# A change to a kernel

A Trainium2 kernel in raw Bass. Each change is traced through the code before it is run; then its result is given, and at the end why.

## The inputs

From the reference program:

~~~python
D_MODEL = 2048
BATCH = 1
SEQ = 256
DEPTH = 1
HEAD_DIM = 128
NSA_HEADS = 8
NSA_KV_HEADS = 2
CMP_LEN = 32
CMP_STRIDE = 16
CMP_HIDDEN = 2 * HEAD_DIM
SEL_BLOCK = 64
SEL_TOP_N = 16
NSA_WINDOW = 512
NSA_Q_CHUNK = 64
SWA_HEADS = 8
SWA_KV_HEADS = 2
SWA_WINDOW = 128
MOBA_HEADS = 8
MOBA_KV_HEADS = 2
MOBA_BLOCK = 256
MOBA_TOP_K = 3
MOBA_Q_CHUNK = 16
BAND_BLOCK = 128
N_BUCKETS = 32
BUCKET_MAX_DIST = 128
TOTAL_HEADS = NSA_HEADS + SWA_HEADS + MOBA_HEADS
N_BRANCHES = 3
MIX_WIDTH = NSA_HEADS * HEAD_DIM
D_FF = 4 * D_MODEL
RMS_EPS = 1e-6
NEG_INF = -1e30
FORCE_SCORE = 1e30
TINY = 1e-30
SPLIT_POINTS = tuple(int(v) for v in np.cumsum(SPLIT_SIZES)[:-1])
D_IN = sum(SPLIT_SIZES)
MEM_LEN = 256
EPS = 1e-6
POOL_WINDOWS = (2, 4, 8, 16)
POOL_GROUP_DIM = D_MODEL // 8
POOL_DIM = POOL_GROUP_DIM * len(POOL_WINDOWS)
HGRN_DK = 128
HGRN_DV = 128
HGRN_HEADS = D_MODEL // 256
HGRN_DIM = HGRN_HEADS * HGRN_DK
MIX_DIM = POOL_DIM + HGRN_DIM
IN_DIM = POOL_DIM + 4 * HGRN_DIM
def setup_inputs(seed=0):
    out = dict(first_inputs(seed))
    for name, value in second_inputs(seed + 1).items():
        if name != "x":
            out[name + "_2"] = value
    return out
def setup_inputs(seed=0):
    import zlib
    import numpy as np
    out = dict(_drawn_inputs(seed))
    spreads = {}
    factors = {'cmp_pos': 2.849,
     'swa_sinks': 8.0,
     'norm_mix': 7.232,
     'pool_scale_2': 3.863,
     'hgrn_norm_2': 8.0,
     'norm_xattn_2': 6.613,
     'norm_mem_2': 4.675,
     'norm_final_2': 7.973,
     'norm_mlp': 3.277,
     'norm_ffn_2': 8.0}
    for name, (base, spread) in spreads.items():
        noise = np.random.default_rng([zlib.crc32(name.encode()), seed]).standard_normal(out[name].shape)
        drawn = base * np.exp(spread * noise) if base else spread * noise
        out[name] = jnp.asarray(drawn.astype(out[name].dtype))
    for name, factor in factors.items():
        out[name] = (out[name] * factor).astype(out[name].dtype)
    return out
~~~

## The kernel

This version passes the check below. Parts that the changes do not touch are left out, as marked.

~~~python
from contextlib import ExitStack, contextmanager
import itertools
import math
import numpy as np
import concourse.bass as bass
from concourse import mybir
from concourse.alu_op_type import AluOpType as ALU
F32 = mybir.dt.float32
F32R = mybir.dt.float32r
U32 = mybir.dt.uint32
I32 = mybir.dt.int32
ACT = mybir.ActivationFunctionType
AX = mybir.AxisListType
ENG = mybir.EngineType
P = 128
D = 2048
S = 256
NH = S // P
DK = D // P
# ... lines 20 to 29 left out
N_EXP = 16
HALF = P // 2
# ... lines 32 to 36 left out
class Count:
    loop = None
    def __init__(self, ctx, nc, name, start=1):
        self.h, self.name, self.n, self.used = ctx.enter_context(nc.semaphore(name)), name, start, 0
        if start:
            nc.gpsimd.sem_inc(self.h, start)
    def now(self):
        if Count.loop and Count.loop[1].get(self.name):
            it, per = Count.loop
            return it * per[self.name] + (self.n + self.used)
        return self.n + self.used
    def inc(self, instruction, by=1):
        instruction.then_inc(self.h, by)
        if Count.loop:
            assert self.name in Count.loop[1], self.name
            self.used += by
        else:
            self.n += by
        return self.now()
class Slots:
    def __init__(self, low, high):
        self.parts = low, high
    def __getitem__(self, key):
        p, k, n = key
        if isinstance(k, slice):
            part = k.start // DK
# ... lines 63 to 65 left out
def build(nc, a, out):
    ctx = ExitStack()
    with ctx:
        def sb(name, shape, dt=F32):
            return ctx.enter_context(nc.sbuf_tensor(name, shape, dt))
# ... lines 71 to 75 left out
        pe, act, dve, pool, sp = nc.tensor, nc.scalar, nc.vector, nc.gpsimd, nc.sync
# ... lines 77 to 79 left out
        X = sb("X", [P, NH, D])
        Y = sb("Y", [P, NH * D])
        IDENT = sb("IDENT", [P, P])
# ... lines 83 to 86 left out
        SMALL = sb("SMALL", [P, 512])
# ... lines 88 to 96 left out
        PS = ctx.enter_context(nc.psum_tensor("PS", [P, 8, 512], F32))
# ... lines 98 to 111 left out
        lo_done = ctx.enter_context(nc.semaphore("lo_done"))
# ... lines 113 to 115 left out
        st = [count(f"st{i}") for i in range(2)]
        s_stage = count("s_stage")
        sw = [count(f"sw{i}", 0) for i in range(3)]
        s_act = count("s_act")
        s_dve = count("s_dve")
# ... lines 121 to 138 left out
        def A(i):
            return s_act.inc(i)
        def V(i):
            return s_dve.inc(i)
# ... lines 143 to 145 left out
        def stream_load(plan, beside):
            b = 0
            for passes, tiles in plan:
                def body(it, base, n=2 * len(tiles)):
                    for k, (w, index) in enumerate(tiles):
# ... lines 151 to 154 left out
                        if first - RAW_SLOTS in plain:
                            sp.wait_ge(pe_done, first - RAW_SLOTS + 2 + HL_SLOTS)
                        else:
                            sp.wait_ge(lo_done, it * n + (RAW_SLOTS + splits(first - RAW_SLOTS + 2)))
                        src = w[bass.ds(index(it), 1)].rearrange("t p n -> p (t n)")
                        sp.dma_start(RAW[:, slot:slot + 2, :].rearrange("p s n -> p (s n)"), src).then_inc(raw_in[slot // 2], 16)
# ... lines 161 to 168 left out
        def stream_experts(plan, ring):
            b = experts
            for passes, tiles in plan:
                n = 2 * len(tiles)
                assert n % WIDE_SLOTS == 0
                for it in range(passes):
                    for k, (w, index) in enumerate(tiles):
                        slot = (b - experts) % WIDE_SLOTS
                        if b - experts < RAW_SLOTS:
                            sp.wait_ge(lo_done, splits(b) + 2)
                        elif b - experts == RAW_SLOTS:
                            sp.wait_ge(pe_done, experts + HL_SLOTS)
                        elif b - experts == OWN_SLOTS:
                            sp.wait_ge(s_pe.h, state["routed"])
                        elif b - experts >= WIDE_SLOTS:
                            sp.wait_ge(lo_done, splits(b) + 2 + RAW_SLOTS - WIDE_SLOTS)
                        src = w[index(it)]
                        sp.dma_start(ring(slot, 2), src).then_inc(wide_in[slot // 2], 16)
# ... lines 187 to 198 left out
        def split(b, it=0, per=0):
# ... lines 200 to 205 left out
            act.activation(r["hi"][:, hl, :], r["raw"](k), ACT.Copy).then_inc(hi_done, 1)
            dve.wait_ge(hi_done, it * per + (splits(b) + 1))
            dve.tensor_tensor(r["lo"][:, hl, :], r["raw"](k), r["hi"][:, hl, :].bitcast(F32), ALU.subtract).then_inc(lo_done, 1)
        class Stage:
# ... lines 210 to 217 left out
            def gemm(self, blocks, kt0, pair, cols=W512, m=P, lhs=None, hooks={}, ready=None, part=None, x=(XH, XL)):
# ... lines 219 to 222 left out
                for j in range(blocks):
                    b = self.base + self.k
                    split(b + lead, self.it, self.per)
                    pe.wait_ge(lo_done, self.it * self.per + (splits(b) + 1 + RAW_SLOTS))
# ... lines 227 to 301 left out
        def scale(q, src, r):
# ... lines 303 to 306 left out
        def rstd(sums, out_, v, n, width):
            dve.tensor_scalar(v, sums, 1.0 / n, EPS, ALU.mult, ALU.add)
            dve.drain()
            rsqrt(out_, v, width)
        def rsqrt(out_, v, width):
# ... lines 312 to 314 left out
            dve.wait_ge(s_act.h, t)
# ... lines 316 to 324 left out
        R1ST, R2ND = SMALL[:, 468:470], SMALL[:, 470:472]
        def square_sums(src, ready=None):
            ss = SMALL[:, 464:466]
            t = V(dve.drain())
# ... lines 329 to 335 left out
            dve.wait_ge(s_act.h, t)
            rstd(ss, R1ST, SMALL[:, 466:468], D, 2)
            act.wait_ge(s_dve.h, V(dve.drain()))
        SUMS = SMALL[:, 448:464].rearrange("p (w h c) -> p w h c", w=2, h=2)
        def column_sums(c, squares=None, ready=None):
            cols = slice(c * 512, (c + 1) * 512)
            if ready is None:
                t = V(dve.drain())
            if c == 0:
                act.activation(SMALL[:, 500:501], IDENT[:, 0:1], ACT.Sqrt)
            if c == 0 and squares is None:
                act.wait_ge(s_lo.h, s_lo.now())
            if ready is None:
                act.wait_ge(s_dve.h, t)
            else:
                act.wait_ge(*ready)
            act.drain()
            for h in range(NH):
                o = PS[:, 6 + h, :] if squares is None else squares[:, h, :]
                ins = act.activation(o, X[:, h, cols], ACT.Square, accum_out=SUMS[:, 0, h, c:c + 1])
            A(ins)
        def factors_of_x(twice=False, for_act=True):
            n = 4 if twice else 2
            ss, v = SMALL[:, 464:464 + n], SMALL[:, 472:472 + n]
            dve.wait_ge(s_act.h, s_act.now())
            dve.tensor_reduce(ss, SMALL[:, 448:448 + 4 * n].rearrange("p (w c) -> p w c", c=4), AX.X, ALU.add)
            dve.drain()
            dve.tensor_scalar(v[:, 0:2], ss[:, 0:2], 1.0 / D, EPS, ALU.mult, ALU.add)
            dve.drain()
            if twice:
                dve.reciprocal(v[:, 2:4], v[:, 0:2])
                dve.drain()
                dve.tensor_tensor(v[:, 2:4], v[:, 2:4], ss[:, 2:4], ALU.mult)
                dve.drain()
                dve.tensor_scalar(v[:, 2:4], v[:, 2:4], 1.0 / D, EPS, ALU.mult, ALU.add)
                dve.drain()
            rsqrt(SMALL[:, 468:468 + n], v, n)
            if twice:
                dve.tensor_tensor(R2ND, R2ND, R1ST, ALU.mult)
            t = V(dve.drain())
            if for_act:
                act.wait_ge(s_dve.h, t)
        def pe_after_both():
            pe.wait_ge(s_dve.h, s_dve.now())
            pe.wait_ge(s_act.h, s_act.now())
        STAGE = work("stage", 0, 2048, 2)
        def store(pair, ready, slot, dst, func=ACT.Copy, r=None):
            act.wait_ge(pe_done, ready)
            act.wait_ge(st[slot].h, st[slot].now())
# ... lines 385 to 411 left out
        def fence():
            marks = [A(act.drain()), V(dve.drain()), T(pe.drain())]
# ... lines 414 to 420 left out
        dve.sem_inc(lo_done, RAW_SLOTS)
        pe.sem_inc(pe_done, HL_SLOTS)
        def input_rows(c):
            t = slice(c * 512, (c + 1) * 512)
            sp.dma_start(X[:, :, t], a["x"][0].rearrange("(h p) n -> p h n", p=P)[:, :, t]).then_inc(x_in[c], 16)
# ... lines 426 to 456 left out
        def gate_weights():
            act.wait_ge(sw[2].h, sw[2].now())
            t = A(act.activation(SWH[:, :], SW, ACT.Copy))
            dve.wait_ge(s_act.h, t)
# ... lines 461 to 482 left out
        def gate_unit(pair, hooks, base=0, it=None):
# ... lines 484 to 506 left out
        def compress_in(w):
# ... lines 508 to 528 left out
            xc_done[w] = V(dve.drain())
# ... lines 530 to 555 left out
        def compress_products(s, w, part):
            bank = 2 + 2 * w
# ... lines 558 to 569 left out
            if part:
                act.wait_ge(pe_done, s.base + s.k + HL_SLOTS)
# ... lines 572 to 586 left out
        def compress_out(w):
            pe.wait_ge(s_act.h, s_act.now())
# ... lines 589 to 611 left out
        def cmp_bias():
# ... lines 613 to 619 left out
            V(dve.drain())
# ... lines 621 to 623 left out
        def cmp_q(g):
            pe.wait_ge(ld[1].h, ld[1].now())
            pe.wait_ge(s_act.h, s_act.now())
# ... lines 627 to 634 left out
        def cmp_logits():
            pe.wait_ge(s_act.h, s_act.now())
# ... lines 637 to 651 left out
        def cmp_softmax():
            act.wait_ge(s_dve.h, s_dve.now())
            t = A(act.activation(CL, CL, ACT.Exp))
            dve.wait_ge(s_act.h, t)
# ... lines 656 to 712 left out
        def attend(n):
# ... lines 714 to 720 left out
            def transposes():
                if nsa:
                    pe.wait_ge(a_nsa.h, 128)
                    pe.wait_ge(s_act.h, state["ready"][0])
# ... lines 725 to 890 left out
        for it in range(2):
            s = Stage()
            for cc in range(2):
# ... lines 894 to 898 left out
                for m in range(3):
# ... lines 900 to 914 left out
                    merged[c] = s_dve.h, V(dve.drain())
# ... lines 916 to 949 left out
        def hidden_T(t):
            pe.wait_ge(s_act.h, t)
# ... lines 952 to 956 left out
        FG = work("fg", 8192, 2048)
# ... lines 958 to 976 left out
        squares = work("squares", 0, 2048).rearrange("p (w h n) -> p w h n", w=2, h=2)
# ... lines 978 to 1046 left out
        def pool_mean(c):
# ... lines 1048 to 1054 left out
            pe.wait_ge(s_act.h, s_act.now())
# ... lines 1056 to 1059 left out
        def pool_mix(c):
            pe.wait_ge(s_act.h, s_act.now())
# ... lines 1062 to 1067 left out
            dve.wait_ge(m_mixH.h, m_mixH.inc(act.activation(XH[:, 16 + c, :], PS[:, 6 + c % 2, 0:S], ACT.Copy, scale=PSC[:, c:c + 1])))
# ... lines 1069 to 1073 left out
        def first_load():
            act.wait_ge(s_pe.h, pool_read)
            for i in range(2):
                act.wait_ge(st[i].h, st[i].now())
# ... lines 1078 to 1100 left out
        V(dve.drain())
        levels = [32, 16, 8, 4, 2, 1, 0, 64, 128]
        q_gates = ld[1].now()
        for g in range(2):
# ... lines 1105 to 1124 left out
            def forget():
                dve.wait_ge(s_act.h, s_act.now())
# ... lines 1127 to 1134 left out
            def log_sum():
                act.wait_ge(s_dve.h, s_dve.now())
                dve.wait_ge(s_act.h, A(act.activation(EE[0], AA, ACT.Ln)))
# ... lines 1138 to 1143 left out
                V(dve.drain())
            def blocks_of(H, *v):
                return [x.rearrange("p (b n) -> p b n", n=2 * H) for x in v]
            def exponents(n):
# ... lines 1148 to 1160 left out
                act.wait_ge(s_dve.h, V(dve.tensor_tensor(ev_[:, :, 0:H], ref, av[:, :, 0:H], ALU.subtract)))
                A(act.activation(e, e, ACT.Exp))
            exp_done = {}
            def factors(n):
# ... lines 1165 to 1168 left out
                dve.wait_ge(s_act.h, exp_done[n])
                dve.tensor_tensor(ev_[:, :, H:2 * H], ev_[:, :, H:2 * H], qv[:, :, H:2 * H], ALU.mult)
                exp_done[n, "f"] = V(dve.tensor_tensor(ev_[:, :, 0:H], ev_[:, :, 0:H], kv[:, :, 0:H], ALU.mult))
            def products(n):
                H = levels[n]
                lft, rgt = (EE[n % 2], EE[n % 2]) if H else (KK, QQ)
                if H:
                    pe.wait_ge(s_dve.h, exp_done[n, "f"])
                b = 4 if n % 2 == 0 else 6
                if n >= 2:
                    pe.wait_ge(s_dve.h, exp_done[n - 2, "m"])
                if H == 128:
                    for i in range(4):
                        mm = pe.matmul(PS[:, b, i * P:(i + 1) * P], lft[:, i * S:i * S + P], rgt[:, i * S + P:(i + 1) * S],
                                       start=True, stop=True)
                else:
                    for i in range(4):
                        for h in range(NH):
                            c = slice(i * S + h * P, i * S + h * P + P)
                            mm = pe.matmul(PS[:, b + h, i * P:(i + 1) * P], lft[:, c], rgt[:, c], start=True, stop=True)
                exp_done[n, "p"] = T(mm)
            def masked(n):
# ... lines 1191 to 1193 left out
                if H == 128:
                    exp_done[n, "m"] = V(dve.tensor_copy(SC[:, :, P:2 * P], PS[:, b, :].rearrange("p (i n) -> p i n", i=4)))
                    return
                mk = MASK[:, {64: 0, 32: 1, 16: 2, 8: 3, 4: 4, 2: 5, 1: 6, 0: 7}[H], :].bitcast(U32).unsqueeze(1).to_broadcast([P, 4, P])
                dve.memset(SMALL[:, 500:501], 0.0)
# ... lines 1199 to 1201 left out
                exp_done[n, "m"] = V(ins)
            def out_products():
                pe.wait_ge(s_dve.h, s_dve.now())
                pe.wait_ge(ld[1].h, ld[1].now())
                for i in range(4):
                    c = slice(i * P, (i + 1) * P)
# ... lines 1208 to 1212 left out
            def out_squares():
                act.wait_ge(s_pe.h, s_pe.now())
                A(act.activation(EE[1], PS[:, 4:6, :].rearrange("p a n -> p (a n)"), ACT.Square))
                act.wait_ge(ld[2].h, ld[2].now())
                A(act.activation(EE[0], qff, ACT.Sigmoid))
            def out_norm():
                dve.wait_ge(s_act.h, s_act.now())
                dve.wait_ge(ld[2].h, ld[2].now())
                dve.tensor_reduce(HS, EE[1].rearrange("p (i n) -> p i n", i=8), AX.X, ALU.add)
                dve.tensor_tensor(EE[0], EE[0], qff, ALU.mult)
                dve.drain()
                rstd(HS, HR, HV, P, 8)
            def out_gate():
                e8 = EE[0].rearrange("p (i n) -> p i n", i=8)
                dve.tensor_tensor(e8, e8, HR.unsqueeze(2).to_broadcast([P, 8, P]), ALU.mult)
                dve.drain()
                dve.tensor_tensor(e8, e8, HG.unsqueeze(1).to_broadcast([P, 8, P]), ALU.mult)
                dve.drain()
                dve.tensor_tensor(HO[:, :, :], PS[:, 4:6, :], EE[0].rearrange("p (h n) -> p h n", h=2), ALU.mult)
                V(dve.drain())
# ... lines 1233 to 1236 left out
            def exps_of(n):
                exponents(n)
                exp_done[n] = s_act.now()
            steps = {0: [transposes, loads], 1: [forget], 2: [log_sum], 4: [lambda: exps_of(0)]}
            for n in range(len(levels)):
# ... lines 1242 to 1246 left out
                steps[k + 1] = [lambda n=n: products(n)]
# ... lines 1248 to 1255 left out
            for u in range(4):
                hooks = {k - 8 * u: (lambda v=v: [f() for f in v]) for k, v in steps.items() if 8 * u <= k < 8 * u + 8}
                store(u % 2, s.gemm(8, 0, u % 2, hooks=hooks), u % 2, cols_of(XKV, g * D + u * 512))
# ... lines 1259 to 1263 left out
        MK, MV = ([work(f"{n}{b}", at_, 1024, 2) for b, at_ in enumerate(o)] for n, o in (("mk", (3072, 0)), ("mv", (4096, 1024))))
# ... lines 1265 to 1269 left out
        M1, M2, M3 = SMALL[:, 0:2], SMALL[:, 2:4], SMALL[:, 4:6]
        XD = float(W512) ** -0.5
        heads = D // W512
# ... lines 1273 to 1283 left out
        def kv_load(u):
# ... lines 1285 to 1287 left out
            for dst, c in ((MK[u % 2], 0), (MV[u % 2], D)):
# ... lines 1289 to 1292 left out
        def cross(u):
            def query(pair, ready):
                act.wait_ge(pe_done, ready)
                act.wait_ge(m_kqT.h, u)
                for h in range(NH):
                    ins = act.activation(MQ[:, h, :], PS[:, 2 * pair + h, :], ACT.Copy, scale=R1ST[:, h:h + 1])
                state["query"] = ev[pair].h, ev[pair].inc(ins)
            def transposes():
# ... lines 1301 to 1304 left out
                for src, bank in ((MK[u % 2], 6), (MQ, 4)):
                    for i in range(4):
                        for h in range(NH):
                            mm = pe.transpose(PS[:, bank + i // 2, (i % 2) * S + h * P:(i % 2) * S + h * P + P],
                                              src[:, h, i * P:(i + 1) * P], IDENT[:, :])
# ... lines 1310 to 1312 left out
                m_qT.inc(act.activation(MQT.rearrange("p i n -> p (i n)"), PS[:, 4:6, :].rearrange("p a n -> p (a n)"), ACT.Copy))
                dve.wait_ge(m_kqT.h, u + 1)
                m_kT.inc(dve.tensor_copy(MKT.rearrange("p i n -> p (i n)"), PS[:, 6:8, :].rearrange("p a n -> p (a n)")))
            def scores():
# ... lines 1317 to 1323 left out
                dve.tensor_reduce(M1, PS[:, 6, :].rearrange("p (h n) -> p h n", h=NH), AX.X, ALU.max)
# ... lines 1325 to 1329 left out
                for h in range(NH):
                    act.activation(MP[:, h, :], PS[:, 6, h * S:(h + 1) * S], ACT.Exp, scale=XD, bias=M1[:, h:h + 1], accum_out=M2[:, h:h + 1])
                m_exp.inc(act.drain())
            def probs_T():
                pe.wait_ge(m_exp.h, u + 1)
                for k in range(2):
                    for h in range(NH):
                        mm = pe.transpose(PS[:, 7, k * S + h * P:k * S + h * P + P], MP[:, h, k * P:(k + 1) * P], IDENT[:, :])
                act.wait_ge(m_pT.h, m_pT.inc(mm))
                act.wait_ge(m_value.h, u)
                m_pTc.inc(act.activation(MPT.rearrange("p k n -> p (k n)"), PS[:, 7, :], ACT.Copy))
# ... lines 1341 to 1360 left out
        def add_head(u, hooks={}, after=None):
            s = Stage()
            pe.wait_ge(s_lo.h, state["hidden", u])
            for c in range(4):
                hk = {k - 2 * c: f for k, f in hooks.items() if 2 * c <= k < 2 * c + 2}
                add_to_x(c % 2, s.gemm(2, 16 + 4 * u, c % 2, hooks=hk), slice(c * 512, (c + 1) * 512))
                if after:
                    after(c)
            s.end()
        TRI, ONES, IOTA = (Y[:, c:c + P] for c in (2304, 2432, 2560))
        SQUARES = Y[:, 0:1024].rearrange("p (h n) -> p h n", h=2)
        RANK = SMALL[:, 40:44]
        RESET = Y[:, 2688:2720]
# ... lines 1374 to 1385 left out
        def router_weights():
            dve.wait_ge(sw[2].h, sw[2].now())
            w = SW[:, 0:DK * 20].rearrange("p (k n) -> p k n", n=20)
            t = V(dve.tensor_tensor(w, w, GAIN[:, 5, :].unsqueeze(2).to_broadcast([P, DK, 20]), ALU.mult))
            act.wait_ge(s_dve.h, t)
            t = A(act.activation(SWH[:, 0:DK * 20], SW[:, 0:DK * 20], ACT.Copy))
            dve.wait_ge(s_act.h, t)
            dve.wait_ge(ld[0].h, ld[0].now())
            dve.tensor_scalar(RESET.rearrange("p (g n) -> p g n", n=4), RANK.unsqueeze(1).to_broadcast([P, 8, 4]), 3.5, None, ALU.is_lt)
            m_router.inc(dve.tensor_tensor(SWL[:, 0:DK * 20], SW[:, 0:DK * 20], SWH[:, 0:DK * 20].bitcast(F32), ALU.subtract))
        def rows_T_of_x(c):
            pe.wait_ge(*x_final[c])
            x_T[c] = transpose_split(X, 4 * c + 4, 16, banks=(4, 5), j0=4 * c)
# ... lines 1399 to 1410 left out
        def token_hi(c):
            t = slice(c * 512, (c + 1) * 512)
            act.wait_ge(*x_final[c])
            m_thi.inc(act.activation(HTOK[0][:, :, t], X[:, :, t], ACT.Copy))
        def token_lo(c):
            t = slice(c * 512, (c + 1) * 512)
            dve.wait_ge(m_thi.h, c + 1)
            m_tlo.inc(dve.tensor_tensor(HTOK[1][:, :, t], X[:, :, t], HTOK[0][:, :, t].bitcast(F32), ALU.subtract))
        def routed_T(c):
# ... lines 1420 to 1422 left out
            column_sums(c, squares=SQUARES)
# ... lines 1424 to 1449 left out
        def keep_on(n):
            for _ in range(n):
                pe.matmul(PS[:, 0, 0:P], IDENT[:, :], IDENT[:, :], start=True, stop=True)
        rows_T_of_x(3)
        column_sums(3, squares=SQUARES, ready=x_final[3])
        factors_of_x(for_act=False)
        keep_on(6)
        mm = router_part(3)
        state["routed"] = T(mm)
        act.wait_ge(s_pe.h, state["routed"])
        LOGT = SMALL[0:20, 192:448]
        logits_out = A(act.activation(LOGT, PS[0:20, 7, 0:S], ACT.Copy))
        keep_on(3)
        pe.wait_ge(s_act.h, logits_out)
        for h in range(NH):
            mm = pe.transpose(PS[:, 7, h * 20:(h + 1) * 20], LOGT[:, h * P:(h + 1) * P], IDENT[0:20, 0:20])
# ... lines 1466 to 1469 left out
        for x in (s_act, s_dve, s_pe):
# ... lines 1471 to 1478 left out
        FG = sb("FINAL", [P, 2048])[:, :]
        stream_experts(plan[-2:], ring_at)
        COMB = GATE[:, :, 0:16]
        GROUPS, E4, OHG, CG = (SMALL[:, c:c + 8].rearrange("p (h n) -> p h n", h=2) for c in (0, 64, 56, 24))
        BEST1, BEST2 = SMALL[:, 8:16], SMALL[:, 16:24]
        T1, T2, PG, WB, TG, R1 = (SMALL[:, 72 + 2 * i:74 + 2 * i] for i in range(6))
        SEL, SEL2, O1, O2, COUNT, OG1, OG2, CHOSEN = (SMALL[:, c:c + 32] for c in (192, 224, 256, 292, 324, 356, 388, 128))
        SLOT = SMALL[:, 160:192].rearrange("p (h n) -> p h n", h=2)
# ... lines 1487 to 1494 left out
        def wide(v, n):
            return v.unsqueeze(2).to_broadcast([P, v.shape[1], n])
        groups = OHG.rearrange("p h n -> p (h n)")
        group_counts = CG.rearrange("p h n -> p (h n)")
        dve.tensor_tensor(by_half(SEL), logits[:, :, 4:20], wide(R1ST, 16), ALU.mult)
        dve.tensor_tensor(GROUPS, logits[:, :, 0:4], wide(R1ST, 4), ALU.mult)
        dve.drain()
        dve.tensor_reduce(BEST1, by_group(SEL), AX.X, ALU.max)
        dve.tensor_reduce(TG, GROUPS, AX.X, ALU.max)
# ... lines 1504 to 1507 left out
        dve.tensor_tensor_scan(COUNT, RESET, O1, 0.0, ALU.mult, ALU.add)
        dve.tensor_tensor_scan(group_counts, RESET[:, 0:8], groups, 0.0, ALU.mult, ALU.add)
# ... lines 1510 to 1513 left out
        dve.scalar_tensor_tensor(out=SEL2, in0=O1, scalar=-3e38, in1=SEL, op0=ALU.mult, op1=ALU.add)
        dve.tensor_tensor(by_group(OG1), by_group(O1), wide(groups, 4), ALU.mult)
        dve.drain()
        dve.tensor_reduce(BEST2, by_group(SEL2), AX.X, ALU.max)
# ... lines 1518 to 1520 left out
        dve.tensor_tensor_scan(COUNT, RESET, O2, 0.0, ALU.mult, ALU.add)
# ... lines 1522 to 1525 left out
        chosen = V(dve.tensor_tensor(CHOSEN, OG1, OG2, ALU.add))
        RB, RR = Y[:, 1792:2048], Y[:, 2048:2304].rearrange("p (h n) -> p h n", h=2)
        for h in range(NH):
            ins = dve.tensor_scalar(RR[:, h, :], ONES, R1ST[:, h:h + 1], None, ALU.mult)
        factors_spread = V(ins)
        def weights():
# ... lines 1532 to 1535 left out
            dve.tensor_reduce(T1, by_half(BEST1), AX.X, ALU.add)
            dve.tensor_reduce(T2, by_half(BEST2), AX.X, ALU.add)
            dve.drain()
            dve.tensor_tensor(E4, GROUPS, wide(TG, 4), ALU.subtract)
            t = V(dve.tensor_tensor(WB, T2, T1, ALU.subtract))
            act.wait_ge(s_dve.h, t)
            A(act.activation(E4, E4, ACT.Exp))
            t = A(act.activation(WB, WB, ACT.Exp))
            dve.wait_ge(s_act.h, t)
            dve.tensor_reduce(PG, E4, AX.X, ALU.add)
            dve.tensor_scalar(T1, WB, 1.0, None, ALU.add)
# ... lines 1547 to 1555 left out
            dve.tensor_tensor(OG1, OG1, OG2, ALU.add)
            dve.drain()
            dve.tensor_tensor(COMB, by_half(OG1), wide(PG, 16), ALU.mult)
            V(dve.drain())
# ... lines 1560 to 1570 left out
        ROUNDED = pair_memory.enter_context(nc.sbuf_tensor("ROUNDED", [P, 3072], F32R))
        GT = ROUNDED[:, 0:512].rearrange("p (x n) -> p x n", x=2)
        G2 = ROUNDED[:, 512:1024].rearrange("p (h n) -> p h n", h=2)
        YH, YL = (ROUNDED[:, c:c + 1024].rearrange("p (b n) -> p b n", b=2) for c in (1024, 2048))
        SIG, HID, HIDT = (Y[:, c:c + 512] for c in (0, 512, 1024))
        G1 = Y[:, 1536:1792].rearrange("p (h n) -> p h n", h=2)
        CW = SMALL[:, 288:290]
# ... lines 1578 to 1589 left out
        m_yh = Count(ctx, nc, "m_yh", 0)
        m_yl = Count(ctx, nc, "m_yl", 0)
        m_out = Count(ctx, nc, "m_out", 0)
        m_add = Count(ctx, nc, "m_add", 0)
        def pick(g):
            if g:
                dve.wait_ge(m_gath.h, m_gath.now())
            for h in range(NH):
                ins = dve.tensor_tensor(G2[:, h, :].rearrange("p (x n) -> p x n", x=4), IOTA[:, 0:HALF].unsqueeze(1).to_broadcast([P, 4, HALF]),
                                        SLOT[:, h, 4 * g:4 * g + 4].unsqueeze(2).to_broadcast([P, 4, HALF]), ALU.is_equal)
            m_pick.inc(ins)
        def gather_products(g, u):
            bank = 6 if u % 2 else (0 if g else 4)
# ... lines 1603 to 1613 left out
            for k in range(4):
                kt = 4 * u + k
                for part in range(2):
                    for h in range(NH):
                        mm = pe.matmul(PS[:, bank + k // 2, (k % 2) * 256:(k % 2) * 256 + 256],
                                       HTOK[part][:, h, kt * P:(kt + 1) * P], G2[:, h, :],
                                       start=part + h == 0, stop=part + h == 2)
                if k % 2:
                    marks.append(m_gath.inc(mm))
            return bank, marks
# ... lines 1624 to 1631 left out
        def norms_out(g):
# ... lines 1633 to 1635 left out
            m_rsC.inc(act.activation(RB, PS[:, 6, 0:256], ACT.Copy))
            dve.wait_ge(m_rsC.h, g + 1)
        def slots_out(g, u, bank, marks):
            for k in range(4):
                if k % 2 == 0:
                    dve.wait_ge(m_gath.h, marks[k // 2])
                ins = dve.scalar_tensor_tensor(out=XS[:, 4 * u + k, :], in0=PS[:, bank + k // 2, (k % 2) * 256:(k % 2) * 256 + 256],
# ... lines 1643 to 1651 left out
        dve.tensor_reduce(R1[:, 0:1], PS[:, 1, 0:16], AX.X, ALU.max)
        dve.drain()
        dve.tensor_scalar(FULL[:, :], R1[:, 0:1], HALF + 0.5, None, ALU.is_gt)
        full_known = V(dve.drain())
# ... lines 1656 to 1661 left out
        for e in (pool, sp):
            e.wait_ge(s_dve.h, full_known)
        ld[3].inc(act.dma_start(FG, a["norm_final_2"].partition_broadcast(P)), 16)
        full = nc.values_load(FULL[0:1, 0:1], min_val=0, max_val=1)
        at_branch = {c.name: c.n for c in counts}, dict(at), list(bank_free)
        def rows(p):
            if p:
                dve.wait_ge(m_rowsT.h, m_rowsT.now())
            for x in range(2):
                for h in range(NH):
                    ins = dve.tensor_scalar(G1[:, h, x * HALF:(x + 1) * HALF], IOTA[:, 0:HALF],
                                            SLOT[:, h, 2 * p + x:2 * p + x + 1], None, ALU.is_equal)
            m_rows.inc(ins)
        def rows_T(p):
# ... lines 1676 to 1681 left out
            for h in range(NH):
                pe.transpose(PS[:, 7, h * P:(h + 1) * P], G1[:, h, :], IDENT[:, :])
# ... lines 1684 to 1686 left out
            if p >= 2:
                act.wait_ge(m_out.h, m_out.now() - 4)
                act.wait_ge(m_yl.h, m_yl.now() - 4)
            act.activation(GT[:, p % 2, :], PS[:, 7, 0:256], ACT.Copy)
            act.activation(CW[0:HALF, p % 2:p % 2 + 1], PS[0:HALF, 7, 256:257], ACT.Copy)
            m_rowsC.inc(act.activation(CW[HALF:P, p % 2:p % 2 + 1], PS[HALF:P, 7, 257:258], ACT.Copy))
        combined = [0]
        def tile_pair(b, x):
            k = b + 2 * x - experts
            slot = k % WIDE_SLOTS
            pe.wait_ge(wide_in[slot // 2], 16 * (k // WIDE_SLOTS + 1))
            return ring_at(slot, 2).rearrange("p (k n) -> p k n", k=4)
        def two_products(b, bank, lhs, first, last):
            w = [tile_pair(b, 0), tile_pair(b, 1)]
            for q in range(4):
                for x in range(2):
                    mm = pe.matmul(PS[x * HALF:(x + 1) * HALF, bank, :], lhs(q, x), w[x][:, q, :],
                                   start=first and q == 0, stop=last and q == 3)
                    if q == 3:
                        mm.then_inc(lo_done, 2)
        def used(b):
            return splits(b) + RAW_SLOTS
        def expert_pair(p):
            g, base = p // 2, experts + 48 * p
            def slots(t):
                return lambda q, x: XS[:, 4 * t + q, (2 * (p % 2) + x) * HALF:(2 * (p % 2) + x + 1) * HALF]
# ... lines 1713 to 1717 left out
            for m in range(2):
                for t in range(4):
# ... lines 1720 to 1726 left out
                    two_products(base + 16 * m + 4 * t, m, slots(t), t == 0, t == 3)
                    if p and m == 0 and t == 0:
                        scatter(4 * p - 1)
# ... lines 1730 to 1734 left out
                if m == 0:
                    act.wait_ge(lo_done, used(base + 16))
                    if p:
                        act.wait_ge(m_hid.h, m_hid.now())
                    m_sig.inc(act.activation(SIG, PS[:, 0, :], ACT.Sigmoid))
            dve.wait_ge(m_sig.h, m_sig.now())
            dve.tensor_tensor(SIG, SIG, PS[:, 0, :], ALU.mult)
            dve.drain()
            dve.wait_ge(lo_done, used(base + 32))
            if p:
                dve.wait_ge(m_hidT.h, m_hidT.now())
            m_hid.inc(dve.tensor_tensor(HID, SIG, PS[:, 1, :], ALU.mult))
            pe.wait_ge(m_hid.h, m_hid.now())
            pe.wait_ge(m_slots.h, m_slots.now())
            for k in range(4):
                mm = pe.transpose(PS[:, 6, k * P:(k + 1) * P], HID[:, k * P:(k + 1) * P], IDENT[:, :])
            act.wait_ge(m_hidT.h, m_hidT.inc(mm))
            m_hidC.inc(act.activation(HIDT, PS[:, 6, :], ACT.Copy))
# ... lines 1753 to 1758 stand in the diff
                act.wait_ge(lo_done, used(base + 36 + 4 * c))
                if n >= 2:
                    act.wait_ge(m_out.h, n - 1)
                yh, ps, cw = YH[:, c % 2, :], PS[:, 2 + c % 2, :], CW[:, p % 2:p % 2 + 1]
                dve.wait_ge(m_yh.h, m_yh.inc(act.activation(yh, ps, ACT.Copy, scale=cw)))
                m_yl.inc(dve.scalar_tensor_tensor(out=YL[:, c % 2, :], in0=ps, scalar=cw, in1=yh.bitcast(F32),
                                                  op0=ALU.mult, op1=ALU.subtract))
                if p % 2 and g < 3:
# ... lines 1767 to 1818 stand in the diff
            SG = Y[:, 1024:2048]
            HIDDEN = tuple(dense_memory.enter_context(nc.sbuf_tensor(n, [P, 8, S], F32R)) for n in ("HIDDEN_H", "HIDDEN_L"))
            HI2, LO2 = (dense_memory.enter_context(nc.sbuf_tensor(n, [P, 2, BLK], F32R)) for n in ("HI2", "LO2"))
            def expert_hidden(e, gate, up):
                act.wait_ge(pe_done, gate[1])
                act.wait_ge(s_dve.h, s_dve.now())
                t = A(act.activation(SG, pair_ap(gate[0]).rearrange("p h n -> p (h n)"), ACT.Sigmoid))
                dve.wait_ge(s_act.h, t)
                sg3 = SG.rearrange("p (h n) -> p h n", h=2)
                ev[gate[0]].inc(dve.tensor_tensor(sg3, sg3, pair_ap(gate[0]), ALU.mult))
                dve.drain()
                dve.wait_ge(pe_done, up[1])
                dve.wait_ge(s_tp.h, s_tp.now())
                for h in range(NH):
                    ins = dve.scalar_tensor_tensor(out=HB[:, h, :], in0=pair_ap(up[0])[:, h, :], scalar=COMB[:, h, bass.ds(e, 1)],
                                                   in1=sg3[:, h, :], op0=ALU.mult, op1=ALU.mult)
                ev[up[0]].inc(ins)
                return V(dve.drain())
# ... lines 1837 to 1841 left out
            def dense_pair(s, it):
                state["down"] = s.it * s.per + (s.base + HL_SLOTS)
                r = {}
                for m in range(2):
                    for t in range(4):
                        for x in range(2):
                            r[m, x] = 2 * m + x, s.gemm(2, 0, 2 * m + x, part=(4 * t, DK))
# ... lines 1849 to 1851 left out
                for c in range(4):
                    add_to_x(c % 2, s.gemm(4, 0, c % 2, x=HIDDEN), slice(c * 512, (c + 1) * 512))
            with nc.Else():
# ... lines 1855 to 1860 left out
                for b in range(1):
                    split(experts + b)
                lead, hooks, ready = first_unit(GAIN[:, 5, :], 0, scaled=(X, R1ST))
# ... lines 1864 to 1866 left out
                pe.wait_ge(s_lo.h, ready[7])
                weights()
                with loop(N_EXP // 2 - 1, {"ev0": 3, "ev1": 3, "ev2": 1, "ev3": 1, "s_act": 2, "s_dve": 2, "s_tp": 4, "s_hi": 4, "s_lo": 4}) as it:
                    s = Stage(it)
                    dense_pair(s, it)
                s.end()
                s = Stage()
                dense_pair(s, N_EXP // 2 - 1)
                s.end()
                fence()
                for c in range(4):
                    column_sums(c)
                fence()
                factors_of_x()
                dve.wait_ge(ld[3].h, ld[3].now())
                for q in range(4):
                    c = slice(q * 512, (q + 1) * 512)
                    for h in range(NH):
                        ins = dve.scalar_tensor_tensor(out=X[:, h, c], in0=X[:, h, c], scalar=R1ST[:, h:h + 1], in1=FG[:, c],
                                                       op0=ALU.mult, op1=ALU.mult)
                    act.wait_ge(s_dve.h, V(ins))
                    st[0].inc(act.dma_start(out[0, :, c].rearrange("(h p) n -> p h n", p=P), X[:, :, c]), 16)
            assert at["b"] == total and at["stage"] == len(plan)
        act.wait_ge(st[0].h, st[0].now())
        act.wait_ge(st[1].h, st[1].now())
def make_plan(a):
    plan = []
    def unit(w, group, per=0, tall=D // W512, at=0):
        return [(a[w], lambda it, j=j: it * (per * tall) + (at + group * tall + j)) for j in range(tall)]
    def rows(w, r0, tall, per=1):
        return [(a[w], lambda it, c=c: it * per + (c * tall + r0)) for c in range(4)]
    plan.append((1, unit("w_in", 0)))
    plan.append((2, unit("w_in", 1, 2) + unit("w_in", 2, 2)))
    plan.append((3, unit("w_in", 5, 2) + unit("w_in", 6, 2)))
    merge = [(1, unit("w_in", 11 + u)) for u in range(12)]
    plan.append(merge[0])
    beside = [(a["cmp_w1"], lambda it, n=n: n) for n in range(8)]
    plan.append((1, sum((beside[2 * n:2 * n + 2] + merge[1][1][n:n + 1] for n in range(4)), [])))
    plan += merge[2:]
    for group in (0, 2):
        plan.append((1, sum((unit("w_branch", group + u, 0, 2, 8 * m) for u in range(2) for m in range(3)), [])))
    def square(w):
        plan.append((1, unit(w, 0) + unit(w, 1)))
# ... lines 1910 to 1924 left out
    for passes, first in ((N_EXP // 2 - 1, 0), (1, N_EXP // 2 - 1)):
# ... lines 1926 to 1956 left out
def tiled(w, rows=W512, cols=W512):
    w = np.asarray(w)
    w = w.reshape(-1, w.shape[-2] // rows, rows // P, P, w.shape[-1] // cols, cols)
    return w.transpose(0, 4, 1, 3, 2, 5).reshape(-1, P, rows // P * cols)
# ... lines 1961 to 1965 left out
def kernel(**inputs):
# ... lines 1967 to 1980 left out
    out = nc.dram_tensor("out", (1, S, D), F32, kind="ExternalOutput").ap()
# ... lines 1982 to 1984 left out
~~~

## The check

Each version is built for the chip and then run in the instruction-level simulator with its race detector on. The run must end, and the outputs must be finite and agree with the reference within bounds. A version can fail by a data race, a semaphore race, a deadlock, NaN or inf, wrong values, a read of memory that it has not written, or a refusal by the build. The simulator fills memory that was never written with NaN and refuses most reads of bytes that still belong to an earlier tile.

## Change 1, to the kernel above

~~~diff
--- before.py
+++ after.py
@@ -1753,6 +1753,8 @@
             pe.wait_ge(m_hidC.h, m_hidC.now())
             for c in range(4):
                 n = 4 * p + c
+                if n == 2 * N_EXP - 1:
+                    break
                 if n >= 2:
                     pe.wait_ge(m_yl.h, n - 1)
                 two_products(base + 32 + 4 * c, 2 + c % 2, lambda q, x: HIDT[:, q * P + x * HALF:q * P + (x + 1) * HALF], True, True)
@@ -1767,52 +1769,108 @@
                     gather(g + 1, c)
                 if c:
                     scatter(n - 1, last_columns if p == N_EXP // 2 - 1 else None)
+            if p == N_EXP // 2 - 1:
+                last_chunk(p, base + 44)
+        LAST_SUMS = SMALL[:, 292:302].rearrange("p (h c) -> p h c", h=2)
+        m_half = Count(ctx, nc, "m_half", 0)
+        m_sq = Count(ctx, nc, "m_sq", 0)
+        squared = [0, 0]
+        def squares(h, cols, k, added):
+            act.wait_ge(m_add.h, added)
+            act.wait_ge(m_sq.h, squared[h])
+            squared[h] = m_sq.inc(act.activation(Y[:, h * 512:h * 512 + cols.stop - cols.start], X[:, h, cols], ACT.Square,
+                                    accum_out=LAST_SUMS[:, h, k:k + 1]))
         def last_columns(c):
-            column_sums(c)
+            t = slice(c * 512, (c + 1) * 512)
             if c == 0:
+                act.activation(SMALL[:, 500:501], IDENT[:, 0:1], ACT.Sqrt)
+            for h in range(NH):
+                squares(h, t, c, m_add.now())
+            if c == 1:
                 dve.wait_ge(ld[3].h, ld[3].now())
-            else:
-                t = slice((c - 1) * 512, c * 512)
-                dve.wait_ge(s_act.h, squared[c - 1])
-                dve.tensor_tensor(X[:, :, t], X[:, :, t], FG[:, t].unsqueeze(1).to_broadcast([P, 2, 512]), ALU.mult)
-            squared[c] = s_act.now()
-        squared = {}
-        def scatter(n, after=None):
+                dve.wait_ge(m_sq.h, 2)
+                dve.tensor_tensor(X[:, :, 0:512], X[:, :, 0:512], FG[:, 0:512].unsqueeze(1).to_broadcast([P, 2, 512]), ALU.mult)
+        def last_chunk(p, b):
+            n = 4 * p + 3
+            w = [tile_pair(b, 0), tile_pair(b, 1)]
+            yh, yl, cw = YH[:, 1, :], YL[:, 1, :], CW[:, p % 2:p % 2 + 1]
+            def products(a):
+                pe.wait_ge(m_yl.h, n - 1 + a)
+                for q in range(4):
+                    for x in range(2):
+                        mm = pe.matmul(PS[x * HALF:(x + 1) * HALF, 3 - a, 0:256], HIDT[:, q * P + x * HALF:q * P + (x + 1) * HALF],
+                                       w[x][:, q, a * 256:(a + 1) * 256], start=q == 0, stop=q == 3)
+                        if a and q == 3:
+                            mm.then_inc(lo_done, 2)
+                if a == 0:
+                    act.wait_ge(m_half.h, m_half.inc(mm))
+                    act.wait_ge(m_out.h, n - 1)
+                else:
+                    act.wait_ge(lo_done, used(b + 4))
+                t = slice(a * 256, (a + 1) * 256)
+                dve.wait_ge(m_yh.h, m_yh.inc(act.activation(yh[:, t], PS[:, 3 - a, 0:256], ACT.Copy, scale=cw)))
+                return m_yl.inc(dve.scalar_tensor_tensor(out=yl[:, t], in0=PS[:, 3 - a, 0:256], scalar=cw, in1=yh[:, t].bitcast(F32),
+                                                         op0=ALU.mult, op1=ALU.subtract))
+            def scatter_half(a, split):
+                t = slice(a * 256, (a + 1) * 256)
+                o = 4 + 2 * a
+                pe.wait_ge(m_yl.h, split)
+                if a == 0:
+                    pe.wait_ge(m_add.h, n - 1)
+                for h in range(NH):
+                    for part, y in enumerate((yh, yl)):
+                        mm = pe.matmul(PS[:, o + h, 0:256], GT[:, p % 2, h * P:(h + 1) * P], y[:, t], start=part == 0, stop=part == 1)
+                dve.wait_ge(m_out.h, m_out.inc(mm))
+                x = X[:, :, 1536 + a * 256:1792 + a * 256]
+                return m_add.inc(dve.tensor_tensor(x, PS[:, o:o + 2, 0:256], x, ALU.add))
+            split0 = products(0)
+            scatter(n - 1, bank=0)
+            added = m_add.now()
+            squares(0, slice(1024, 1536), 2, added)
+            split1 = products(1)
+            squares(1, slice(1024, 1536), 2, added)
+            added = scatter_half(0, split0)
+            for h in range(NH):
+                squares(h, slice(1536, 1792), 3, added)
+            added = scatter_half(1, split1)
+            squares(0, slice(1792, 2048), 4, added)
+            dve.drain()
+            dve.tensor_tensor_reduce(Y[:, 1024:1280], X[:, 1, 1792:2048], X[:, 1, 1792:2048], 1.0, 0.0, ALU.mult, ALU.add,
+                                     LAST_SUMS[:, 1, 4:5])
+        def scatter(n, after=None, bank=4):
             p, c = n // 4, n % 4
             pe.wait_ge(m_yl.h, n + 1)
             pe.wait_ge(m_rowsC.h, p + 1)
             if n == 0:
                 pe.wait_ge(m_slots.h, 4)
-            if n:
+            if n and bank == 4:
                 pe.wait_ge(m_add.h, n)
             for h in range(NH):
                 for part, y in enumerate((YH, YL)):
-                    mm = pe.matmul(PS[:, 4 + h, :], GT[:, p % 2, h * P:(h + 1) * P], y[:, c % 2, :], start=part == 0, stop=part == 1)
+                    mm = pe.matmul(PS[:, bank + h, :], GT[:, p % 2, h * P:(h + 1) * P], y[:, c % 2, :], start=part == 0, stop=part == 1)
             dve.wait_ge(m_out.h, m_out.inc(mm))
             x = X[:, :, c * 512:(c + 1) * 512]
-            m_add.inc(dve.tensor_tensor(x, PS[:, 4:6, :], x, ALU.add))
+            m_add.inc(dve.tensor_tensor(x, PS[:, bank:bank + 2, :], x, ALU.add))
             if after:
                 after(c)
         with nc.If(full == 0):
             for p in range(N_EXP // 2):
                 expert_pair(p)
-            scatter(2 * N_EXP - 1, last_columns)
-            factors_of_x()
-            for c in (0, 3, 1, 2):
+            ss, v = SMALL[:, 464:466], SMALL[:, 472:474]
+            dve.drain()
+            dve.wait_ge(m_sq.h, m_sq.now())
+            dve.tensor_reduce(ss, LAST_SUMS, AX.X, ALU.add)
+            dve.drain()
+            rstd(ss, R1ST, v, D, 2)
+            act.wait_ge(s_dve.h, V(dve.drain()))
+            for c, h in ((0, 0), (1, 0), (0, 1), (1, 1), (2, 0), (2, 1), (3, 0), (3, 1)):
                 t = slice(c * 512, (c + 1) * 512)
-                for h in range(NH):
-                    o, r = X[:, h, t], R1ST[:, h:h + 1]
-                    if c < 2:
-                        ins = act.activation(o, o, ACT.Copy, scale=r)
-                    elif c == 2:
-                        ins = dve.tensor_scalar(o, o, r, None, ALU.mult)
-                    else:
-                        ins = dve.scalar_tensor_tensor(out=o, in0=o, scalar=r, in1=FG[:, t], op0=ALU.mult, op1=ALU.mult)
-                if c < 2:
-                    sp.wait_ge(s_act.h, A(ins))
+                o, r = X[:, h, t], R1ST[:, h:h + 1]
+                if c == 0:
+                    sp.wait_ge(s_act.h, A(act.activation(o, o, ACT.Copy, scale=r)))
                 else:
-                    sp.wait_ge(s_dve.h, V(ins))
-                st[0].inc(sp.dma_start(out[0, :, t].rearrange("(h p) n -> p h n", p=P), X[:, :, t]), 16)
+                    sp.wait_ge(s_dve.h, V(dve.scalar_tensor_tensor(out=o, in0=o, scalar=r, in1=FG[:, t], op0=ALU.mult, op1=ALU.mult)))
+                st[0].inc(sp.dma_start(out[0, h * P:(h + 1) * P, t], o), 16)
         pair_memory.close()
         with ExitStack() as dense_memory:
             HB = Y[:, 0:1024].rearrange("p (h n) -> p h n", h=2)
~~~

### Trace

**1. Hunks in order.**
- `if n == 2 * N_EXP - 1: break` leaves chunk n = 31 (p = 7, c = 3) out of the loop.
- `last_chunk(7, base + 44)` is added. It touches PSUM banks 0–7, YH/YL slot 1, X, lo_done, m_yl, m_yh, m_out and m_add.
- New names are LAST_SUMS (SMALL 292:302), m_half, m_sq, and `squares`, which writes Y 0:1024.
- `last_columns` uses `squares` in place of `column_sums`.
- `scatter` gains `bank`.
- The tail of `nc.If(full == 0)` has a new reduction and eight half-row stores on st[0], where there were four.

**2. Loop trips at p = 7.** At c = 1 (n = 29) `scatter(28, last_columns)` runs; at c = 2, `scatter(29, last_columns)`. The break then skips `scatter(30)` in the loop, and last_chunk issues it as `scatter(n - 1, bank=0)`. Before p = 7 the value n = 31 is not reached. The tile argument base + 32 + 4·3 = base + 44 agrees with the call.

**3. `products(0)` and `products(1)`.** Does bank 3 still hold chunk 29? `pe.wait_ge(m_yl.h, n - 1 + a)` gives 30 for a = 0, which is chunk 29's YL, the last reader of bank 3. For a = 1 it gives 31, which is chunk 30's YL, the last reader of bank 2. Each half lies in its own bank, and x selects rows 0–63 or 64–127, so the two open groups sit in different quadrants, which the Trainium skill's PSUM page calls independent. Completion of half 0 is m_half on the last matmul (q = 3, x = 1); matmuls complete in program order, so x = 0 is covered. Half 1 adds lo_done 2 + 2, and ACT waits `used(b + 4)` = used(base + 48), the old value.

**4. YH/YL slot 1.** Its old reader is scatter(29). ACT waits `m_out` at 30, met by scatter(29), and DVE's YL write follows m_yh. The marks are split0 = 32 and split1 = 33.

**5. `scatter(30, bank=0)`.** The m_add wait is skipped. Who last read banks 0 and 1? DVE made SIG and HID from them, and PE passed `m_hid` before transposing HID. Gathers into bank 0 stop after `g < 3`, at p = 5, and PE waits on m_slots in each pair. The DVE add waits m_out = 31 and raises m_add to 31.

**6. `scatter_half`.** Half 0 writes banks 4 and 5 after `m_add >= 30`, the add that read scatter(29). Half 1 writes banks 6 and 7. Bank 6 held the HIDT transpose, behind `m_hidC`; bank 7 held rows_T, behind `m_rowsC >= 8` in scatter(30). The hidden lines of rows_T could add uses, but none is visible. m_out reaches 33 and m_add reaches 33.

**7. Cyclic waiting.** ACT order is: yh0, squares (m_add 31), yh1, squares (32), squares (33). PE order is: products(0), scatter(30), products(1), half 0, half 1. DVE order is: yl0, add 30, yl1, add, add. Squares at 31 need add 30, which needs scatter(30), issued before products(1). Nothing waits on a later entry of its own chain.

**8. `squares` bytes.** Y 0:1024 is SIG and HID. SIG's reader is done by m_hid, HID's by m_hidT, on which ACT waited. The m_sq values run 1, 2 (c = 0), 3, 4 (c = 1), 5, 6 (third column), 7, 8 (1536:1792), 9 (row half 0, 1792:2048). Each wait on `squared[h]` orders the next write of the same half of Y. SMALL 292:302 was O2, a routing scratch, and the writes come after seven pairs; CW at 288:290 is disjoint.

**9. X columns 0:512 times FG.** DVE waits ld[3] and `m_sq >= 2`. That means both squares have read, and they in turn waited m_add 29, so the add has landed. The later ACT scaling follows `act.wait_ge(s_dve.h, V(dve.drain()))`.

**10. `tensor_tensor_reduce`.** Y 1024:1280 is HIDT, last read by products(1); DVE has passed m_out 33, later on PE. The drain before it covers the X write, which the Trainium skill's Vector page says program order alone does not. LAST_SUMS[:, 1, 4:5] completes the tenth sum. A drain and `m_sq` at 9 precede the reduce of [P, 2, 5], so each byte has a writer. The positional order of its arguments is not settled by a printed line.

**11. Name reuse.** `squares` was a work buffer earlier in build; the definition replaces it. `column_sums` takes its own parameter by that name, so the Else path is untouched.

**12. The stores.** The If path now runs eight times `st[0].inc(sp.dma_start(...), 16)`: 128 increments, where four stores gave 64. Who waits? After both branches come `act.wait_ge(st[0].h, st[0].now())` and the st[1] wait, with nothing between the Else block and them. `at_branch` saves `c.n` for each count, and the Else path must start from those values; its printed tail makes four stores, 64. The restoring lines (1855–1860) are left out. With the restore, the final target is base + 64 for either path, which matched the old If path.

On the new If path the sum is base + 128. The wait can then be met by half of the increments, from any of the eight stores in flight. The DMA page states that completion is not FIFO per issuing engine, and that waiting on a partial sum of DMAs that share a semaphore proves nothing about which landed. No other printed wait orders stores five to eight before the end. Without a restore, the target would be base + 192 and never met on this path; the saved tuple speaks against that.

**13. Weighing.** Compute, PSUM banks and sums all close. The one fault is the end wait on st[0], whose target of 64 no longer equals the 128 increments of the If path. It holds on every schedule of that path, though the data itself would still be right. The forecast is a report on that semaphore, with some room left for a checker that does not look at a surplus after the last wait.

Verdict before the run: it fails with a semaphore race (chance of passing: 36 in 100).

### Result

The version failed with a semaphore race.

~~~text
SemaphoreRace: Activation (I-18755) waits for semaphore $129 st0 >= 481, which can be met by SP (I-16148) (incremented it to 433), SP (I-16151) (incremented it to 449), SP (I-16154) (incremented it to 465), SP (I-16157) (incremented it to 481) and also by SP (I-16160) (incremented it to 497), SP (I-16163) (incremented it to 513), SP (I-16166) (incremented it to 529), SP (I-16169) (incremented it to 545): on hardware the wait may pass after either.
~~~

## Trying a fix

Step 12 found this fault. SP's eight stores raise st0 from 417 to 545, whereas Activation's last wait targets 481, four stores' worth. The repair tried here leaves four stores on st[0], as in the Else path, and counts the other four on a semaphore waited for inside the If.

~~~diff
--- before.py
+++ after.py
@@ -1775,4 +1775,5 @@
         m_half = Count(ctx, nc, "m_half", 0)
         m_sq = Count(ctx, nc, "m_sq", 0)
+        m_store = Count(ctx, nc, "m_store", 0)
         squared = [0, 0]
         def squares(h, cols, k, added):
@@ -1871,5 +1872,6 @@
                 else:
                     sp.wait_ge(s_dve.h, V(dve.scalar_tensor_tensor(out=o, in0=o, scalar=r, in1=FG[:, t], op0=ALU.mult, op1=ALU.mult)))
-                st[0].inc(sp.dma_start(out[0, h * P:(h + 1) * P, t], o), 16)
+                (m_store if h else st[0]).inc(sp.dma_start(out[0, h * P:(h + 1) * P, t], o), 16)
+            act.wait_ge(m_store.h, m_store.now())
         pair_memory.close()
         with ExitStack() as dense_memory:
~~~

Half h = 0 raises st[0] by 64, to exactly 481, and half h = 1 raises m_store to 64, which ACT awaits before leaving the If. Every store is then waited for in full, and neither target has a surplus. The Else path never touches m_store. The new risks are one more semaphore against the limit and a hidden use of the same name. A second fault masked by this report is possible, but the other steps found none. Chance of passing: 88 in 100.

The patched version passed the check.

The pass confirms that four stores on `st[0]` and four on `m_store`, each waited for in full, satisfy the checker; the patched version was not run on a chip. It cures the fault: the final wait and the added wait in the If together cover all eight stores. All eight half-row stores stay in place, and the price is one semaphore and a second ACT wait. The two hunks were not tested apart.

## Why change 1 failed

The deciding rule is settled from the tools' source: among DMA increments of one semaphore, such as the +16 of these stores, one that a `>=` wait did not count is safe only when it is ordered after that wait, or after the increments that the wait counted. The surplus stores were neither.

Before the change, four stores on each side of the branch matched the one target after the join.

On a chip the wait may pass while output rows are still in flight. Whether anything after the kernel's end would wait for them is not printed, so harm there is likely but not run.

The trace in hindsight. The forecast was right, and step 12 decided it.

Step 7 is false in its list "yh1, squares (32)": after `products(1)` comes `squares(1, slice(1024, 1536), 2, added)`, which still waits for 31, before the ones at 32. No cycle follows from it.

Step 12 inferred the restored count from `at_branch`, with lines 1855 to 1860 left out; the target in the message bears that inference out. Steps 6 and 10 left open the hidden lines of rows_T and the argument order of `tensor_tensor_reduce`. The patched version changes neither and passed, so the check accepts both.

To carry over. When a change alters the number of DMAs on one side of a runtime branch, total the increments per semaphore on both paths and compare each total with the wait after the join.
